# A change to a kernel

A Trainium2 kernel in Tile for eight cores. Each change is traced through the code before it is run; then its result is given, and at the end why.

## The inputs

From the reference program:

~~~python
D_MODEL = 1024
BATCH = 1
SEQ = 256
DEPTH = 2
N_A_LAYERS = DEPTH // 2
N_B_LAYERS = DEPTH - N_A_LAYERS
EPS = 1e-6
N_ADA = 6
MLSTM_HEADS = 4
MLSTM_QK_DIM = D_MODEL // (2 * MLSTM_HEADS)
MLSTM_V_DIM = D_MODEL // MLSTM_HEADS
MLSTM_CHUNK = 64
GATE_SOFTCAP = 15.0
MLSTM_QK_W = MLSTM_HEADS * MLSTM_QK_DIM
MLSTM_V_W = MLSTM_HEADS * MLSTM_V_DIM
MLSTM_PROJ = 2 * MLSTM_QK_W + MLSTM_V_W + D_MODEL + 2 * MLSTM_HEADS
FOX_HEADS = 8
FOX_HEAD_DIM = D_MODEL // FOX_HEADS
Q_BLOCK = 128
PEER_HEADS = 8
PEER_KEYS = 128
PEER_EXPERTS = PEER_KEYS * PEER_KEYS
PEER_QUERY_DIM = 256
PEER_HALF = PEER_QUERY_DIM // 2
PEER_TOPK = 16
PEER_TOKEN_CHUNK = 128
kernel_name = "yoco_mlstm_fox_peer_adaln"
F32 = jnp.float32
_drawn_inputs = setup_float32
def setup_float32(seed: int = 0) -> dict:
    key = jax.random.key(0)
    ks = jax.random.split(key, 26)
    D = D_MODEL
    s = D ** -0.5
    def nrm(k, shape, scale):
        return jax.random.normal(k, shape, F32) * scale
    def gain(k, shape):
        return 1.0 + 0.02 * jax.random.normal(k, shape, F32)
    return {
        "x": nrm(ks[0], (BATCH, SEQ, D), 1.0),
        "c": nrm(ks[1], (BATCH, D), 1.0),
        "ada_w": nrm(ks[2], (DEPTH, D, N_ADA * D), s),
        "ada_b": nrm(ks[3], (DEPTH, N_ADA * D), 0.02),
        "mix_norm": gain(ks[4], (DEPTH, D)),
        "ffn_norm": gain(ks[5], (DEPTH, D)),
        "a_w_in": nrm(ks[6], (N_A_LAYERS, D, MLSTM_PROJ), s),
        "a_b_i": nrm(ks[7], (N_A_LAYERS, MLSTM_HEADS), 0.1),
        "a_b_f": 3.0 + 3.0 * jax.random.uniform(ks[8], (N_A_LAYERS, MLSTM_HEADS), F32),
        "a_h_norm": gain(ks[9], (N_A_LAYERS, D)),
        "a_w_out": nrm(ks[10], (N_A_LAYERS, D, D), s),
        "kv_ada_w": nrm(ks[11], (D, 2 * D), s),
        "kv_ada_b": nrm(ks[12], (2 * D,), 0.02),
        "kv_norm": gain(ks[13], (D,)),
        "kv_w": nrm(ks[14], (D, 2 * D + FOX_HEADS), s),
        "kv_b_f": 2.0 + 0.5 * jax.random.normal(ks[15], (FOX_HEADS,), F32),
        "kv_k_norm": gain(ks[16], (FOX_HEAD_DIM,)),
        "b_w_qo": nrm(ks[17], (N_B_LAYERS, D, 2 * D), s),
        "b_q_norm": gain(ks[18], (N_B_LAYERS, FOX_HEAD_DIM)),
        "b_w_out": nrm(ks[19], (N_B_LAYERS, D, D), s),
        "peer_wq": nrm(ks[20], (DEPTH, D, PEER_HEADS * PEER_QUERY_DIM), s),
        "peer_subkeys": nrm(ks[21], (DEPTH, 2, PEER_KEYS, PEER_HALF), PEER_HALF ** -0.5),
        "peer_u": nrm(ks[22], (DEPTH, PEER_EXPERTS, D), s),
        "peer_v": nrm(ks[23], (DEPTH, PEER_EXPERTS, D), PEER_HEADS ** -0.5),
    }
def setup_float32(seed=0):
    import zlib
    import numpy as np
    out = dict(_drawn_inputs(seed))
    spreads = {}
    factors = {'a_b_i': 8.0,
     'a_h_norm': 3.208,
     'kv_ada_b': 4.393,
     'kv_norm': 6.573,
     'kv_k_norm': 7.718,
     'b_q_norm': 8.0}
    for name, (base, spread) in spreads.items():
        noise = np.random.default_rng([zlib.crc32(name.encode()), seed]).standard_normal(out[name].shape)
        drawn = base * np.exp(spread * noise) if base else spread * noise
        out[name] = __import__('jax').numpy.asarray(drawn.astype(out[name].dtype))
    for name, factor in factors.items():
        out[name] = (out[name] * factor).astype(out[name].dtype)
    return out
def setup_inputs():
    return {k: jnp.asarray(v).astype(jnp.bfloat16) for k, v in setup_float32(0).items()}
~~~

## The kernel

This version passes the check below. Parts that the changes do not touch are left out, as marked.

~~~python
import numpy as np
import concourse.bass as bass
import concourse.tile as tile
from concourse import mybir
F32 = mybir.dt.float32
BF = mybir.dt.bfloat16
U32 = mybir.dt.uint32
AF = mybir.ActivationFunctionType
OP = mybir.AluOpType
AX = mybir.AxisListType
EPS = 1e-6
T = 256
D = 1024
NEG = -1.0e30
ALL8 = ("core_a", "core_b", "hbm")
GROUPS = [list(range(8))]
def input_shard_spec():
    return {
        "peer_wq": (None, None, ALL8),
        "a_w_out": (None, None, ALL8),
        "b_w_out": (None, None, ALL8),
        "peer_u": (None, ALL8, None),
        "peer_v": (None, ALL8, None),
    }
def kernel(tc, ins, outs):
# ... lines 26 to 29 left out
    def ds(start, n):
        return bass.ds(start, n)
# ... lines 32 to 40 left out
    ):
        def bank(dtype=F32, n=512):
            return ps.tile([128, n], dtype, name="bank", tag="bank")
        def bankb(dtype=F32, n=512):
            return psb.tile([128, n], dtype, name="bankb", tag="bankb")
        def exchange(out_ap, in_ap, **kw):
            with tc.collective(replica_groups=GROUPS, shared_outs=[out_ap], sems=1) as cc:
                (recv,) = cc.sems
                inc = cc.remote_dma_broadcast_einops(out_ap, in_ap, remote_sem=recv, **kw)
                cc.wait_inc(recv, inc, acquire=[out_ap])
        SYNC = mybir.DependencyInfo(mybir.DependencyClass.Sync, mybir.DependencyReason.DATA)
        NOSYNC = mybir.DependencyInfo(mybir.DependencyClass.NoSync, mybir.DependencyReason.DATA)
        chain = [None]
        def load(out, in_, gate=None):
            i = sp.dma_start(out=out, in_=in_)
            if chain[0] is not None:
                tc.add_manual_dep(i.ins, chain[0].ins.name, NOSYNC, reason="order of the loads")
            if gate is not None:
                after(i, gate)
            chain[0] = i
            return i
        def after(later, earlier):
            tc.add_manual_dep(later.ins, earlier.ins.name, SYNC, reason="order of the transfers")
        act.preload_act_table_set("natural_log_exp_and_others")
        crow = cst.tile([8, 128], BF, name="crow")
        sp.dma_start(out=crow[:], in_=ins["c"].rearrange("a (k p) -> (a k) p", p=128))
        early = wts.tile([128, 16384], BF, name="early", tag="uT")
# ... lines 68 to 71 left out
        rows_a = cst.tile([2, 128], BF, name="rows_a")
# ... lines 73 to 76 left out
        rows = cst.tile([56, 128], BF, name="rows")
# ... lines 78 to 84 left out
        gb = cst.tile([1, 4], BF, name="gb")
# ... lines 86 to 91 left out
        ident = cst.tile([128, 128], BF, name="ident")
        identf = cst.tile([128, 128], F32, name="identf")
# ... lines 94 to 97 left out
        ones_ff = cst.tile([128, 128], F32, name="ones_ff")
        dve.memset(ones_ff[:], 1.0)
        epsc = cst.tile([128, 1], F32, name="epsc")
        dve.memset(epsc[:], EPS)
        maskT = cst.tile([128, 128], BF, name="maskT")
        maskQ = cst.tile([128, 128], BF, name="maskQ")
# ... lines 104 to 109 left out
        tri2 = cst.tile([128, 256], F32, name="tri2")
# ... lines 111 to 113 left out
        iota16 = cst.tile([128, 16], BF, name="iota16")
        pool.iota(iota16[:], pattern=[[1, 16]], base=0, channel_multiplier=0, allow_small_or_imprecise_dtypes=True)
        iota_j = cst.tile([128, 128, 16], BF, name="iota_j")
# ... lines 117 to 119 left out
        cf = cst.tile([128, 8], F32, name="cf")
        sg = cst.tile([128, 8], F32, name="sg")
# ... lines 122 to 127 left out
        def split3(dst, src, tmp_ap):
            for i in range(3):
                dve.tensor_copy(dst[:, :, i], src)
                if i < 2:
                    dve.tensor_tensor(src, src, dst[:, :, i], op=OP.subtract)
        csT = cst.tile([128, 8, 3], BF, name="csT")
        split3(csT, cf[:], sg)
        def matvec(blocks, nm):
            n = len(blocks)
            p = bank()
            for b, (sw, i) in enumerate(blocks):
                for k in range(8):
                    pe.matmul(p[:, b * 3:b * 3 + 3], lhsT=sw[:, k, i * 128:(i + 1) * 128], rhs=csT[:, k, :],
                              start=(k == 0), stop=(k == 7))
            def total():
                o = cst.tile([128, n], F32, name=nm)
                dve.tensor_reduce(o[:], p[:, 0:3 * n].rearrange("p (b i) -> p b i", i=3), axis=AX.X, op=OP.add)
                return o
            return total
        bcol = bank()
        pe.matmul(bcol[:, 0:2], lhsT=rows_a[:], rhs=ident[0:2, 0:2], start=True, stop=True)
        bA = cst.tile([128, 2], F32, name="bA")
# ... lines 150 to 152 left out
        modA = cst.tile([128, 8, 2], F32, name="modA")
        exchange(modA[:], modA_s[:], repeat="R p f -> S p R f")
        NW = 642
        w_in = wts.tile([128, 8, NW], BF, name="w_in", tag="wmix")
# ... lines 157 to 168 left out
        for l, nm in enumerate(("a_w_out", "b_w_out")):
            w = cst.tile([128, 8, 128], BF, name="w_out%d" % l)
            wout.append(w)
        def load_wout(l, nm):
            load(out=wout[l][:], in_=ins[nm][0].rearrange("(k p) n -> p k n", p=128))
        skr = [cst.tile([128, 2, 128], BF, name="skr%d" % l) for l in range(2)]
        def load_wq(l):
            load(out=skr[l][:], in_=ins["peer_subkeys"][l].rearrange("h k d -> k h d"))
            w = wts.tile([128, 8, 256], BF, name="wq", tag="wq")
            load(out=w[:], in_=ins["peer_wq"][l].rearrange("(k p) n -> p k n", p=128))
            return w
        def load_v(l, gate):
            w = wts.tile([128, 16, D], BF, name="vw", tag="vw")
            for q in range(4):
                load(w[:, q * 4:q * 4 + 4, :],
                     ins["peer_v"][l, q * 512:(q + 1) * 512, :].rearrange("(k p) n -> p k n", p=128), gate)
            return w
        def load_u(l):
            src = ins["peer_u"][l].rearrange("(k p) n -> p k n", p=128)
            w = wts.tile([128, 16, D], BF, name="us0", tag="vw")
            def part(qs, gate=None):
                for q in qs:
                    load(w[:, q * 4:q * 4 + 4, :], src[:, q * 4:q * 4 + 4, :], gate)
            return w, part, [w[:, i, :] for i in range(16)]
        def load_u1(qs, res, gate):
            src = ins["peer_u"][1].rearrange("(k p) n -> p k n", p=128)
            for q in qs:
                if q % 4 < 2:
                    w = stg.tile([128, 2, D], BF, name="us", tag="stage")
                elif q % 4 == 2:
                    big = st.tile([128, 4, D], BF, name="usb", tag="hb")
                    w = big[:, 0:2]
                else:
                    w = big[:, 2:4]
                load(w[:, :, :], src[:, q * 2:q * 2 + 2, :], gate)
                res += [w[:, 0, :], w[:, 1, :]]
# ... lines 205 to 208 left out
        xT0 = st.tile([128, 8, T], BF, name="xT0", tag="xs")
# ... lines 210 to 215 left out
        ssx = tmp.tile([128, 2], F32, name="ssx", tag="ssx", bufs=1)
        for tb in range(2):
            sqx = st.tile([128, D], F32, name="sqx%d" % tb, tag=("hb", "za")[tb])
# ... lines 219 to 223 left out
        def rstd(dst, src, n):
            i = act.activation(dst, src, AF.Ln, scale=1.0 / n, bias=epsc[:])
            act.activation(dst, dst, AF.Exp, scale=-0.5)
            return i
        rstd(ssx[:], ssx[:], D)
        r0p = bank()
        for tb in range(2):
            dg = tmp.tile([128, 128], F32, name="dg", tag="dg")
            dve.tensor_scalar(dg[:], identf[:], ssx[:, tb:tb + 1], None, op0=OP.mult)
            pe.matmul(r0p[:, tb * 128:(tb + 1) * 128], lhsT=ones_ff[:], rhs=dg[:], start=True, stop=True)
        r0 = tmp.tile([128, T], F32, name="r0", tag="rstd")
        dve.tensor_copy(r0[:], r0p[:, 0:T])
# ... lines 236 to 238 left out
        xh0 = st.tile([128, 8, T], F32, name="xh0", tag="hb")
# ... lines 240 to 243 left out
        cols = cst.tile([128, 56], F32, name="cols")
        act.copy(cols[:], pcol[:, 0:56])
        late = {}
        def gaincol(name, gain, sc):
            a = cst.tile([128, 8], F32, name=name)
            late[name] = dve.scalar_tensor_tensor(a[:], in0=sc, scalar=1.0, in1=gain, op0=OP.add, op1=OP.mult)
            return a
        modA_f = modA[:].rearrange("p r f -> p (r f)")
        A_m0, sh_m0 = gaincol("A_m0", cols[:, 0:8], modA_f[:, 8:16]), modA_f[:, 0:8]
        xnhl = st.tile([128, 2, 8, T], BF, name="xnhl", tag="xn2")
        for k in range(8):
            x32 = tmp.tile([128, T], F32, name="x32", tag="x32")
# ... lines 256 to 259 left out
        def shift_out(wf, sh3, nm, m=128):
            p = bank()
            for k in range(8):
                pe.matmul(p[0:m, 0:3], lhsT=wf(k), rhs=sh3[:, k, :], start=(k == 0), stop=(k == 7))
            o = cst.tile([128, 1], F32, name=nm)
            o3 = tmp.tile([128, 3], F32, name="o3", tag="o3", bufs=1)
            act.activation(o3[0:m, :], p[0:m, 0:3], AF.Copy, accum_out=o[0:m, :])
            return o
        def proj3(dst, w, c0, l0, x, part):
            a, b, c = ((w[0], 0, c0), (w[0], 1, c0), (w[1], 0, l0))[part]
            for k in range(8):
                pe.matmul(dst, lhsT=a[:, k, c:c + 128], rhs=x[:, k, b, :], start=(part == 0 and k == 0),
                          stop=(part == 2 and k == 7))
        def publish(xo, window=None, pre=None):
            hl = tmp.tile([128, 2, T], BF, name="hl", tag="hl", bufs=1)
            act.copy(hl[:, 0, :], xo[:])
            sqo = tmp.tile([128, T], F32, name="sqo", tag="sqk")
            act.activation(sqo[:], xo[:], AF.Square, scale=D ** -0.5)
            dve.tensor_tensor(hl[:, 1, :], xo[:], hl[:, 0, :], op=OP.subtract)
            xall = st.tile([128, 8, 2, T], BF, name="xall", tag="xall")
# ... lines 280 to 283 left out
            ssr = tmp.tile([1, T], F32, name="ssr", tag="ssr", bufs=1)
            act.copy(ssr[:], prow_[0:1, 0:T])
            ssall = tmp.tile([8, T], F32, name="ssall", tag="ssall", bufs=1)
# ... lines 287 to 294 left out
            def columns():
                pr = bank()
                for tb in range(2):
                    pe.matmul(pr[:, tb:tb + 1], lhsT=ssall[:, tb * 128:(tb + 1) * 128], rhs=ones_ff[0:8, 0:1], start=True, stop=True)
                rcol = tmp.tile([128, 2], F32, name="rcol", tag="rcol")
                rstd(rcol[:], pr[:, 0:2], 1)
                return rcol
            def rows_():
                pr = bank()
                pe.matmul(pr[:, 0:T], lhsT=ones_ff[0:8, :], rhs=ssall[:], start=True, stop=True)
                r = tmp.tile([128, T], F32, name="rstd", tag="rstd")
                rstd(r[:], pr[:, 0:T], 1)
                return r
            return xall, columns, rows_
        def softplus_neg(src_ps, nm):
            t = tmp.tile([128, T], F32, name=nm, tag="sgt", bufs=1)
            dve.tensor_scalar(t[:], src_ps, -1.0, 40.0, op0=OP.mult, op1=OP.min)
            act.activation(t[:], t[:], AF.Exp)
            act.activation(t[:], t[:], AF.Ln, bias=1.0)
            return t
        def mix_out(zhl, nterm, w):
            zall = st.tile([128, 8, nterm, T], BF, name="zall", tag="za")
            exchange(zall[:], zhl[:, 0:nterm, :], repeat="R p h f -> S p R h f")
            def finish(gi, xo):
                py = bank()
                n = 0
                for k in range(8):
                    for b in range(nterm):
                        pe.matmul(py[:, 0:T], lhsT=w[:, k, :], rhs=zall[:, k, b, :], start=(n == 0), stop=(n == 8 * nterm - 1))
                        n += 1
                xo2 = tmp.tile([128, T], F32, name="xo2", tag="xown")
                dve.scalar_tensor_tensor(xo2[:], in0=py[:, 0:T], scalar=gown[:, gi:gi + 1], in1=xo[:], op0=OP.mult, op1=OP.add)
                return xo2
            return finish
        class PrepU:
            def __init__(self, us):
                self.us, self.n, self.t, self.pts, self.uT = us, 0, 0, [], None
            def tr(self, n):
                while self.t < n:
                    pt = bankb(BF, 1024)
                    for k in range(8):
                        pe.transpose(pt[:, k * 128:(k + 1) * 128], self.us[self.t][:, k * 128:(k + 1) * 128], ident[:])
                    self.pts.append(pt)
                    self.t += 1
            def ev(self, eng=(0, 1, 0), m=99):
                if self.uT is None:
                    self.uT = wts.tile([128, 8, 2048], BF, name="uT", tag="uT")
                now, self.pts = self.pts[:m], self.pts[m:]
                for pt in now:
                    i = self.n
                    (dve.tensor_copy, act.copy)[eng[i % len(eng)]](
                        self.uT[:, :, i * 128:(i + 1) * 128], pt[:].rearrange("p (k e) -> p k e", k=8))
                    self.n += 1
            def to(self, n, eng=(0, 1, 0)):
                self.ev(eng)
                while self.n < n:
                    self.tr(self.n + 1)
                    self.ev(eng)
        class PrepWk:
            def __init__(self, l, wq_t):
                self.l, self.wq_t = l, wq_t
                self.skT = cst.tile([128, 2, 128], BF, name="skT%d" % l)
                self.skTf = tmp.tile([128, 2, 128], F32, name="skTf", tag="skTf", bufs=1)
                pt = bankb(BF, 1024)
                for p in range(2):
                    pe.transpose(pt[:, p * 128:(p + 1) * 128], skr[l][:, p, :], ident[:])
                dve.tensor_copy(self.skT[:], pt[:, 0:256].rearrange("p (a k) -> p a k", a=2))
                self.wqT = tmp.tile([128, 2, D], BF, name="wqT", tag="oi", bufs=1)
                for p in range(2):
                    pt = bankb(BF, 1024)
                    for k in range(8):
                        pe.transpose(pt[:, k * 128:(k + 1) * 128], wq_t[:, k, p * 128:(p + 1) * 128], ident[:])
                    (dve.tensor_copy if p else act.copy)(self.wqT[:, p, :], pt[:])
            def scale(self, A):
                l = self.l
                pwarm = bankb()
                self.hi = wts.tile([128, 8, 256], BF, name="wk_hi%d" % l, tag="wk_hi")
                self.lo = wts.tile([128, 8, 256], BF, name="wk_lo%d" % l, tag="wk_lo") if l == 0 else None
                for k in range(8):
                    pb = bank()
                    for p in range(2):
                        pe.matmul(pb[:, p * 128:(p + 1) * 128], lhsT=self.wqT[:, p, k * 128:(k + 1) * 128], rhs=self.skT[:, p, :],
                                  start=True, stop=True)
                    if self.lo is None and k % 2:
                        dve.tensor_scalar(self.hi[:, k, :], pb[:, 0:256], A[:, k:k + 1], None, op0=OP.mult)
                    else:
                        act.activation(self.hi[:, k, :], pb[:, 0:256], AF.Identity, scale=A[:, k:k + 1])
                    if self.lo is not None:
                        if k < 6:
                            warm(1, pwarm)
                        dve.scalar_tensor_tensor(self.lo[:, k, :], in0=pb[:, 0:256], scalar=A[:, k:k + 1], in1=self.hi[:, k, :],
                                                 op0=OP.mult, op1=OP.subtract)
            def const(self, sh3):
                self.cbc = cst.tile([128, 256], F32, name="cbc%d" % self.l)
                dve.tensor_copy(self.skTf[:], self.skT[:])
                p = bank()
                for h in range(2):
                    for k in range(8):
                        pe.matmul(p[:, h * 3:h * 3 + 3], lhsT=self.wq_t[:, k, h * 128:(h + 1) * 128], rhs=sh3[:, k, :],
                                  start=(k == 0), stop=(k == 7))
                yield
                c = tmp.tile([128, 2], F32, name="cq", tag="cq", bufs=1)
                dve.tensor_reduce(c[:], p[:, 0:6].rearrange("p (h i) -> p h i", i=3), axis=AX.X, op=OP.add)
                pc = bank()
                for h in range(2):
                    cb = tmp.tile([128, 128], F32, name="cb", tag="dg")
                    dve.tensor_copy(cb[:], c[:, h:h + 1].to_broadcast([128, 128]))
                    if h == 0:
                        yield
                    pe.matmul(pc[:, h * 128:(h + 1) * 128], lhsT=cb[:], rhs=self.skTf[:, h, :], start=True, stop=True)
                yield dve.tensor_copy(self.cbc[:], pc[:, 0:256])
        def warm(n, pwarm):
            for i in range(n):
                pe.matmul(pwarm[:, 0:512], lhsT=ident[:], rhs=iota_j[:, 0:32, :], start=True, stop=True)
        def zipped(*gens):
            gens = list(gens)
            while gens:
                gens = [g for g in gens if next(g, "end") != "end"]
        def peer(l, xo, wk, U, vw, A, sh, gi, window=None, pre=None, fill=None, fill_y=None, idle=None):
            xall, columns, rows_ = publish(xo, window, pre)
            hi, lo, cbc = wk.hi, wk.lo, wk.cbc
            s = tmp.tile([128, 2, 256], F32, name="s", tag="s", bufs=1)
            terms = ((hi, 0), (hi, 1), (lo, 0)) if l == 0 else ((hi, 0),)
            top = tmp.tile([128, 2, 2, 16], F32, name="top", tag="top", bufs=1)
            topi = tmp.tile([128, 2, 2, 16], U32, name="topi", tag="topi", bufs=1)
            best = tmp.tile([128, 2, 16], F32, name="best", tag="best", bufs=1)
            posi = tmp.tile([128, 2, 16], U32, name="posi", tag="posi", bufs=1)
            pk = tmp.tile([128, 3, 2, 16], F32, name="pk", tag="pk", bufs=1)
            pos_u = tmp.tile([128, 2, 2, 16], U32, name="pos_u", tag="pos_u", bufs=1)
            pos_b = tmp.tile([128, 2, 2, 16], BF, name="pos_b", tag="pos_b", bufs=1)
            top_b = tmp.tile([128, 2, 2, 16], BF, name="top_b", tag="top_b", bufs=1)
            def top16(vals, out, outi, w):
                dve.max(out[:, 0:8], vals)
                yield
                rest = tmp.tile([128, w], F32, name="rest", tag="rest" if w == 256 else "resth", bufs=1 if w == 256 else 3)
                dve.match_replace(rest[:], out[:, 0:8], vals, -3.0e38)
                yield
                dve.max_index(outi[:, 0:8], out[:, 0:8], vals)
                yield
                dve.max(out[:, 8:16], rest[:])
                yield
                dve.max_index(outi[:, 8:16], out[:, 8:16], rest[:])
                yield
            def half(tb, p):
                return top16(s[:, tb, p * 128:(p + 1) * 128], top[:, tb, p, :], topi[:, tb, p, :], 128)
            def pairs(tb):
                cand = tmp.tile([128, 16, 16], F32, name="cand", tag="cand", bufs=1)
                dve.tensor_tensor(cand[:], top[:, tb, 0, :].unsqueeze(2).to_broadcast([128, 16, 16]),
                                  top[:, tb, 1, :].unsqueeze(1).to_broadcast([128, 16, 16]), op=OP.add)
                yield
                yield from top16(cand[:].rearrange("p a b -> p (a b)"), best[:, tb, :], posi[:, tb, :], 256)
            def lookup(tb, eng):
                dve.tensor_scalar(pos_u[:, 0, tb], posi[:, tb], 4, None, op0=OP.logical_shift_right)
                yield
                dve.tensor_scalar(pos_u[:, 1, tb], posi[:, tb], 15, None, op0=OP.bitwise_and)
                yield
                eng.tensor_copy(top_b[:, tb], topi[:, tb])
                yield
                dve.tensor_copy(pos_b[:, :, tb], pos_u[:, :, tb])
                yield
                ohs = []
                for a in range(2):
                    oh = tmp.tile([128, 16, 16], BF, name="oh", tag="oh")
                    dve.tensor_tensor(oh[:], pos_b[:, a, tb, :].unsqueeze(2).to_broadcast([128, 16, 16]),
                                      iota16[:].unsqueeze(1).to_broadcast([128, 16, 16]), op=OP.is_equal)
                    ohs.append(oh)
                    yield
                for a in range(2):
                    (dve if a else eng).tensor_tensor(ohs[a][:], ohs[a][:], top_b[:, tb, a, :].unsqueeze(1).to_broadcast([128, 16, 16]),
                                                      op=OP.mult)
                    yield
                if eng is not dve:
                    for n in (8, 4, 2):
                        eng.tensor_tensor(ohs[0][:, :, 0:n], ohs[0][:, :, 0:n], ohs[0][:, :, n:2 * n], op=OP.add)
                    eng.tensor_tensor(pk[:, 0, tb, :], ohs[0][:, :, 0], ohs[0][:, :, 1], op=OP.add)
                for a in range(0 if eng is dve else 1, 2):
                    dve.tensor_reduce(pk[:, a, tb, :], ohs[a][:], axis=AX.X, op=OP.add)
                    yield
            gt = tmp.tile([128, 2, 16], F32, name="gt", tag="gt", bufs=1)
            zs = tmp.tile([128, 2], F32, name="zs", tag="zs", bufs=1)
            pscs = []
            for tb in range(2):
                psc = bank()
                pscs.append(psc)
                n = 0
                for w, b in terms:
                    for k in range(8):
                        pe.matmul(psc[:, 0:256], lhsT=xall[:, k, b, tb * 128:(tb + 1) * 128], rhs=w[:, k, :],
                                  start=(n == 0), stop=(n == 8 * len(terms) - 1))
                        n += 1
                    if tb == 0 and n == 8 * min(len(terms), 2):
                        rcol, r = columns(), rows_()
            act.preload_act_table_set("gelu_and_others")
            def scores(tb):
                return dve.scalar_tensor_tensor(s[:, tb, :], in0=pscs[tb][:, 0:256], scalar=rcol[:, tb:tb + 1], in1=cbc[:],
                                                op0=OP.mult, op1=OP.add)
            g_s = scores(0)
            zipped(half(0, 0), half(0, 1))
            scores(1)
            if l == 0:
                vw = load_v(0, g_s)
            U.tr(16)
            xn = st.tile([128, 8, T], BF, name="xn", tag="xs")
            for k in range(8):
                xk_ = tmp.tile([128, T], F32, name="xk_", tag="sqk")
                pool.tensor_tensor(xk_[:], xall[:, k, 0, :], r[:], op=OP.mult)
                act.activation(xn[:, k, :], xk_[:], AF.Identity, scale=A[:, k:k + 1], bias=sh[:, k:k + 1])
                if k in (0, 2, 4):
                    U.ev((1,), 1)
            ab = st.tile([128, 16, T], BF, name="ab", tag="hb")
            pwarm = bank()
            warm(4, pwarm)
            def dense(i2):
                U.to(i2 * 2 + 2, (1,))
                pa = bankb()
                for ii in range(2):
                    i = i2 * 2 + ii
                    for k in range(8):
                        pe.matmul(pa[:, ii * T:(ii + 1) * T], lhsT=U.uT[:, k, i * 128:(i + 1) * 128], rhs=xn[:, k, :],
                                  start=(k == 0), stop=(k == 7))
                act.activation(ab[:, i2 * 2:i2 * 2 + 2, :], pa[:].rearrange("p (a t) -> p a t", a=2), AF.Gelu)
            n_exp, n_pk, n_g = 2 - l, 4, 6
            for i2 in range(n_exp):
                dense(i2)
            zipped(pairs(0), half(1, 0), half(1, 1))
            look = lookup(0, pool)
            zipped(look, look, pairs(1))
            dve.tensor_tensor(gt[:], best[:], best[:, :, 0:1].to_broadcast([128, 2, 16]), op=OP.subtract)
            act.activation(gt[:], gt[:], AF.Tanh, scale=0.5)
            def gate():
                den = tmp.tile([128, 2, 16], F32, name="den", tag="den", bufs=1)
                for i in range(3):
                    yield
                dve.tensor_scalar(den[:], gt[:], -1.0, 1.0, op0=OP.mult, op1=OP.add)
                yield
                dve.reciprocal(den[:], den[:])
                yield
                dve.scalar_tensor_tensor(gt[:], in0=gt[:], scalar=1.0, in1=den[:], op0=OP.add, op1=OP.mult)
                yield
                dve.tensor_reduce(zs[:], gt[:], axis=AX.X, op=OP.add)
                yield
                dve.reciprocal(zs[:], zs[:])
                yield
                dve.tensor_tensor(pk[:, 2], gt[:], zs[:].unsqueeze(2).to_broadcast([128, 2, 16]), op=OP.mult)
            zipped(lookup(1, dve), gate())
            for i2 in range(n_exp, n_pk):
                dense(i2)
            pkT = bank()
            pkT2 = bank()
            for a in range(3):
                for tb in range(2):
                    dst = pkT if a < 2 else pkT2
                    pe.transpose(dst[0:16, ((a % 2) * 2 + tb) * 128:((a % 2) * 2 + tb + 1) * 128], pk[:, a, tb, :], identf[:])
            pks = tmp.tile([16, 3, T], BF, name="pks", tag="pks", bufs=1)
            dve.tensor_copy(pks[:, 0], pkT[0:16, 0:T])
            act.copy(pks[:, 1], pkT[0:16, T:2 * T])
            dve.tensor_copy(pks[:, 2], pkT2[0:16, 0:T])
            sel = tmp.tile([128, 3, 32], BF, name="sel", tag="sel", bufs=1)
            exchange(sel[:], pks[:], rearrange="R p a (S f) -> S (R p) a f", sizes={"S": 8})
            for i2 in range(n_pk, n_g):
                dense(i2)
            hb = st.tile([128, 2, 16, 128], BF, name="hb", tag="xn2")
            xo2 = tmp.tile([128, T], F32, name="xo2", tag="xown")
            gs2 = st.tile([128, 2, 8, 16, 16], BF, name="gs2", tag="za")
            gr2 = st.tile([128, 2, 8, 16, 16], BF, name="gr2", tag="xall")
            ypart2 = st.tile([128, 2, 8, 128], BF, name="ypart2", tag="xs")
            def onehot(nm, a, t0):
                o = tmp.tile([128, 128, 16], BF, name=nm, tag=nm, bufs=2 if nm == "oj" else 1)
                dve.tensor_tensor(o[:], sel[:, a, t0:t0 + 16].unsqueeze(1).to_broadcast([128, 128, 16]), iota_j[:],
                                  op=OP.is_equal)
                return o
            def gated(o, t0):
                dve.tensor_tensor(o[:], o[:], sel[:, 2, t0:t0 + 16].unsqueeze(1).to_broadcast([128, 128, 16]), op=OP.mult)
            def gates(hf, oj, oi):
                gs = gs2[:, hf]
                for t4 in range(4):
                    pg = bank()
                    for t in range(4):
                        pe.matmul(pg[:, t * 128:(t + 1) * 128], lhsT=oj[:, :, t4 * 4 + t], rhs=oi[:, :, t4 * 4 + t],
                                  start=True, stop=True)
                    dst = gs.rearrange("p s i t -> p (s i) t")[:, :, t4 * 4:t4 * 4 + 4]
                    src = pg[:].rearrange("p (t i) -> p i t", t=4)
                    (dve.tensor_copy if hf and t4 % 2 == 0 else act.copy)(dst, src)
                exchange(gr2[:, hf], gs, rearrange="R p S i t -> S p R i t")
            oj0, oi0 = onehot("oj", 1, 0), onehot("oi", 0, 0)
            gated(oi0, 0)
            oj1 = onehot("oj", 1, 16)
            gates(0, oj0, oi0)
            dense(6)
            oi1 = onehot("oi", 0, 16)
            gated(oi1, 16)
            abv = ab[:].rearrange("p i (r t) -> p i r t", r=8)
            def product(hf, i4):
                late["hb"] = dve.tensor_tensor(hb[:, hf, i4 * 4:i4 * 4 + 4, :].rearrange("p i (r t) -> p i r t", r=8),
                                  gr2[:, hf, :, i4 * 4:i4 * 4 + 4, :].rearrange("p r i t -> p i r t"),
                                  abv[:, i4 * 4:i4 * 4 + 4, :, hf * 16:hf * 16 + 16], op=OP.mult)
            for i4 in range(3):
                product(0, i4)
            gates(1, oj1, oi1)
            dense(7)
            if idle is not None:
                idle()
            product(0, 3)
            for i4 in range(4):
                product(1, i4)
            yrs = []
            for hf in range(2):
# ... lines 602 to 610 left out
                yrecv = st.tile([128, 8, 128], BF, name="yrecv", tag="yr", bufs=2)
# ... lines 612 to 632 left out
        gbf = cst.tile([1, 4], F32, name="gbf")
        dve.tensor_copy(gbf[:, 0:3], gb[:, 0:3])
        gbc = cst.tile([128, 4], F32, name="gbc")
# ... lines 636 to 643 left out
        qT = tmp.tile([128, T], F32, name="qT", tag="qT", bufs=1)
        kT = tmp.tile([128, T], F32, name="kT", tag="kT", bufs=1)
        act.activation(qT[:], pq[:, 0:T], AF.Copy, scale=128.0 ** -0.5)
        dve.tensor_copy(kT[:], pk_[:, 0:T])
        G4 = tmp.tile([128, 2, 2], F32, name="G4", tag="G4", bufs=1)
        dve.tensor_tensor(G4[:], pgt[:, 0:4].rearrange("p (b c) -> p b c", b=2), gbc[:, 0:2].unsqueeze(1).to_broadcast([128, 2, 2]), op=OP.add)
        dve.tensor_scalar(G4[:], G4[:], 300.0, None, op0=OP.min)
        act.activation(G4[:], G4[:], AF.Exp, scale=2.0 / 15.0)
# ... lines 652 to 654 left out
        spc = tmp.tile([128, 2], F32, name="spc", tag="spc", bufs=1)
        act.activation(spc[:], G4[:, :, 1], AF.Exp, scale=-1.0)
        act.activation(spc[:], spc[:], AF.Ln, bias=1.0)
        spb = tmp.tile([128, 2, 128], F32, name="spb", tag="spb", bufs=1)
        dve.tensor_copy(spb[:], spc[:].unsqueeze(2).to_broadcast([128, 2, 128]))
        vS = tmp.tile([128, 2, 256], F32, name="vS", tag="s", bufs=1)
        def value(sb):
            pv = bank()
            for b in range(2):
                for k in range(8):
                    pe.matmul(pv[:, 0:256], lhsT=xnhl[:, b, k, sb * 128:(sb + 1) * 128], rhs=w_in[:, k, 256:512],
                              start=(b == 0 and k == 0), stop=(b == 1 and k == 7))
            (act.copy if sb else dve.tensor_copy)(vS[:, sb, :], pv[:, 0:256])
# ... lines 668 to 679 left out
        R = st.tile([1, 3, T], F32, name="R", tag="hb")
# ... lines 681 to 683 left out
        acol = tmp.tile([128, 2], F32, name="acol", tag="acol", bufs=1)
        act.copy(acol[:], pac[:, 0:2])
        value(1)
        Pm = tmp.tile([128, 2, T], F32, name="Pm", tag="Pm", bufs=1)
# ... lines 688 to 693 left out
        for sb in range(2):
# ... lines 695 to 699 left out
            W = tmp.tile([128, T], F32, name="W", tag="W", bufs=1)
# ... lines 701 to 706 left out
        floor_b = tmp.tile([128, T], F32, name="floor_b", tag="cand", bufs=1)
# ... lines 708 to 718 left out
        Dn = tmp.tile([128, T], F32, name="Dn", tag="rest", bufs=1)
# ... lines 720 to 722 left out
        nsq = tmp.tile([128, 2, T], F32, name="nsq", tag="oj")
        act.activation(nsq[:, 0, :], pnum[:, 0:T], AF.Square)
        n2 = tmp.tile([128, T], F32, name="n2", tag="x32")
# ... lines 726 to 736 left out
        act.activation(Dn[:], Dn[:], AF.Exp, scale=-1.0)
        wk0 = PrepWk(0, wq0)
        z32 = tmp.tile([128, T], F32, name="z32", tag="x32")
        z = tmp.tile([128, 2, T], BF, name="z", tag="z", bufs=1)
        dve.scalar_tensor_tensor(z32[:], in0=pnum[:, 0:T], scalar=cols[:, 40:41], in1=Dn[:], op0=OP.mult, op1=OP.mult)
        act.copy(z[:, 0, :], z32[:])
        g_z = dve.tensor_tensor(z[:, 1, :], z32[:], z[:, 0, :], op=OP.subtract)
        modB_s = modB_f()
        g_modB = dve.tensor_tensor(modB_s[:], modB_s[:], cols[:, 44:56], op=OP.add)
        modB = cst.tile([128, 8, 12], F32, name="modB")
        exchange(modB[:], modB_s[:], repeat="R p f -> S p R f")
        U0 = PrepU(us0)
        x1_out = mix_out(z, 2, wout[0])
        U0.to(5)
        mod0 = cst.tile([128, 32], F32, name="mod0")
        mod1 = cst.tile([128, 48], F32, name="mod1")
        modk = cst.tile([128, 16], F32, name="modk")
        dve.tensor_copy(mod0[:].rearrange("p (r f) -> p r f", r=8), modB[:, :, 0:4])
        dve.tensor_copy(mod1[:].rearrange("p (r f) -> p r f", r=8), modB[:, :, 4:10])
        dve.tensor_copy(modk[:].rearrange("p (r f) -> p r f", r=8), modB[:, :, 10:12])
        A_f0, sh_f0 = gaincol("A_f0", cols[:, 16:24], mod0[:, 16:24]), mod0[:, 8:16]
        us0_load((3,), late["A_f0"])
        wk0.scale(A_f0)
        gown = cst.tile([128, 4], F32, name="gown")
        for i, g in enumerate((mod0[:, 0:8], mod0[:, 24:32], mod1[:, 16:24], mod1[:, 40:48])):
            dve.tensor_copy(gown[:, i:i + 1], g[:, ds(vpid, 1)])
        xo0 = tmp.tile([128, T], F32, name="xo0", tag="xown")
        dve.tensor_copy(xo0[:], xT0[:, ds(vpid, 1), :].rearrange("p a t -> p (a t)"))
        A_m1, A_f1, A_kv = [cst.tile([128, 8], F32, name=nm) for nm in ("A_m1", "A_f1", "A_kv")]
        sh_m1, sh_f1, sh_kv = mod1[:, 0:8], mod1[:, 24:32], modk[:, 0:8]
        s32 = tmp.tile([128, 4, 8], F32, name="s32", tag="s32", bufs=1)
        sh3 = cst.tile([128, 4, 8, 3], BF, name="sh3")
        sh3_f0, sh3_m1, sh3_f1, sh3_kv = sh3[:, 0], sh3[:, 1], sh3[:, 2], sh3[:, 3]
        def more_mods():
            for o, gain, sc in ((A_m1, cols[:, 8:16], mod1[:, 8:16]), (A_f1, cols[:, 24:32], mod1[:, 32:40]),
                                (A_kv, cols[:, 32:40], modk[:, 8:16])):
                dve.scalar_tensor_tensor(o[:], in0=sc, scalar=1.0, in1=gain, op0=OP.add, op1=OP.mult)
            for i, sh in enumerate((sh_f0, sh_m1, sh_f1, sh_kv)):
                dve.tensor_copy(s32[:, i, :], sh)
            split3(sh3[:].rearrange("p a b c -> p (a b) c"), s32[:].rearrange("p a b -> p (a b)"), None)
        more_mods()
        x1 = x1_out(0, xo0)
        def loads0(gate):
            wf = wts.tile([128, 8, 514], BF, name="wf", tag="wmix")
            ksrc = ins["kv_w"].rearrange("(k p) n -> p k n", p=128)
            qsrc = ins["b_w_qo"][0].rearrange("(k p) n -> p k n", p=128)
            for n0, src, c, n in ((0, ksrc, pid * 128, 128), (128, ksrc, pid * 128 + 1024, 128), (256, ksrc, pid + 2048, 1),
                                  (258, qsrc, pid * 128, 128), (386, qsrc, pid * 128 + 1024, 128)):
                load(wf[:, :, n0:n0 + n], src[:, :, ds(c, n)], gate)
            load_wout(1, "b_w_out")
            late["wq1"] = load_wq(1)
            late["U1"] = PrepU([])
            late["wf"] = wf
        def fill0(step):
            wf = late["wf"]
            if step == 0:
                load_u1(range(8), late["U1"].us, late["hb"])
                late["fhi"] = wts.tile([128, 8, 514], BF, name="fhi", tag="fhi")
                late["flo"] = wts.tile([128, 8, 256], BF, name="flo", tag="wk_lo")
            for k in range(step * 2, step * 2 + 2):
                for c0, c1, A, l0 in ((0, 257, A_kv, 0), (258, 514, A_m1, 128)):
                    act.activation(late["fhi"][:, k, c0:c1], wf[:, k, c0:c1], AF.Identity, scale=A[:, k:k + 1])
                    dve.scalar_tensor_tensor(late["flo"][:, k, l0:l0 + 128], in0=wf[:, k, c0:c0 + 128], scalar=A[:, k:k + 1],
                                             in1=late["fhi"][:, k, c0:c0 + 128], op0=OP.mult, op1=OP.subtract)
        def idle0():
            wf = late["wf"]
            wsl = lambda c0, n=128: (lambda k: wf[:, k, c0:c0 + n])
            late["c_f"] = shift_out(wsl(256, 1), sh3_kv, "c_f", 1)
            late["c"] = [shift_out(wsl(0), sh3_kv, "c_k"), shift_out(wsl(258), sh3_m1, "c_q"),
                         shift_out(wsl(128), sh3_kv, "c_v"), shift_out(wsl(386), sh3_m1, "c_o")]
        def fill_y0():
            c_f = late["c_f"]
            fb = cst.tile([1, 1], F32, name="fb")
            dve.tensor_tensor(fb[:], c_f[0:1, :], gbf[0:1, 2:3], op=OP.add)
            pfb = bank()
            pe.matmul(pfb[:, 0:1], lhsT=ones_ff[0:1, 0:128], rhs=fb[:], start=True, stop=True)
            late["wk1"] = PrepWk(1, late["wq1"])
            late["U1"].to(2)
            late["fbc"] = cst.tile([128, 1], F32, name="fbc")
            dve.tensor_copy(late["fbc"][:], pfb[:, 0:1])
        def window0():
            c = wk0.const(sh3_f0)
            next(c)
            next(c)
            U0.to(9, (0,))
            loads0(next(c))
            U0.to(13)
        x2 = peer(0, x1, wk0, U0, None, A_f0, sh_f0, 1, window=window0, pre=lambda: U0.tr(8), fill=fill0, idle=idle0, fill_y=fill_y0)
        U1 = late["U1"]
        fhi, flo = late["fhi"], late["flo"]
        c_k, c_q, c_v, c_o = late["c"]
        xall, columns, rows_ = publish(x2, lambda: U1.to(8), lambda: U1.tr(5))
        def proj1(dst, c0):
            for k in range(8):
                pe.matmul(dst, lhsT=fhi[:, k, c0:c0 + 128], rhs=xall[:, k, 0, :], start=(k == 0), stop=(k == 7))
        pfk, pfq = bank(), bank()
        for part in range(3):
            proj3(pfk[:, 0:T], (fhi, flo), 0, 0, xall, part)
            if part == 1:
                rcol1, r1 = columns(), rows_()
        pf = bank()
        for tb in range(2):
            for k in range(8):
                pe.matmul(pf[:, tb:tb + 1], lhsT=xall[:, k, 0, tb * 128:(tb + 1) * 128], rhs=fhi[:, k, 256:257],
                          start=(k == 0), stop=(k == 7))
        for part in range(3):
            proj3(pfq[:, 0:T], (fhi, flo), 258, 128, xall, part)
        def head_in(nm, pp, cc_):
            o32 = tmp.tile([128, T], F32, name=nm, tag={"fk": "kT", "fq": "qT"}[nm], bufs=1)
            i = dve.tensor_tensor(o32[:], pp[:, 0:T], r1[:], op=OP.mult)
            sq = tmp.tile([128, T], F32, name="sqh", tag="sqk")
            act.activation(sq[:], o32[:], AF.Square, bias=cc_[:, 0:1])
            dve.tensor_scalar(o32[:], o32[:], cc_[:, 0:1], None, op0=OP.add)
            return o32, sq, i
        def head_norm(o32, sq, gcol, sc):
            pms = bank()
            pe.matmul(pms[:, 0:T], lhsT=ones_ff[:], rhs=sq[:], start=True, stop=True)
            gc = cst.tile([128, 1], F32, name="gc%d" % gcol)
            dve.tensor_scalar(gc[:], cols[:, gcol:gcol + 1], sc, None, op0=OP.mult)
            rr = tmp.tile([128, T], F32, name="rstd", tag="rstd")
            rstd(rr[:], pms[:, 0:T], 128)
            def scale():
                dve.scalar_tensor_tensor(o32[:], in0=o32[:], scalar=gc[:, 0:1], in1=rr[:], op0=OP.mult, op1=OP.mult)
            return scale
        fk, sqk, g_v = head_in("fk", pfk, c_k)
        vw1 = load_v(1, g_v)
        f0 = tmp.tile([128, 2], F32, name="f0", tag="f0", bufs=1)
        f1 = tmp.tile([128, 2], F32, name="f1", tag="spc", bufs=1)
        dve.tensor_tensor(f0[:], pf[:, 0:2], rcol1[:], op=OP.mult)
        dve.tensor_scalar(f0[:], f0[:], late["fbc"][:, 0:1], None, op0=OP.add)
        act.activation(f1[:], f0[:], AF.Abs)
        act.activation(f1[:], f1[:], AF.Exp, scale=-1.0)
        act.activation(f1[:], f1[:], AF.Ln, bias=1.0)
        dve.tensor_scalar(f0[:], f0[:], 0.0, None, op0=OP.min)
        dve.tensor_tensor(f1[:], f1[:], f0[:], op=OP.subtract)
        fbb = tmp.tile([128, 2, 128], F32, name="fbb", tag="spb", bufs=1)
        dve.tensor_copy(fbb[:], f1[:].unsqueeze(2).to_broadcast([128, 2, 128]))
        scale_k = head_norm(fk, sqk, 43, 1.0)
        fq, sqq, _ = head_in("fq", pfq, c_q)
        scale_k()
        pv = bank()
        proj1(pv[:, 0:T], 128)
        scale_q = head_norm(fq, sqq, 41, 128.0 ** -0.5)
        vT = tmp.tile([128, T], BF, name="vT", tag="vT", bufs=1)
        v32 = tmp.tile([128, T], F32, name="v32", tag="x32")
        dve.tensor_tensor(v32[:], pv[:, 0:T], r1[:], op=OP.mult)
        dve.tensor_scalar(vT[:], v32[:], c_v[:, 0:1], None, op0=OP.add)
        scale_q()
        po = bank()
        proj1(po[:, 0:T], 386)
        pSs = []
        for tb in range(2):
            n = (tb + 1) * 128
            pS = bank()
            pe.matmul(pS[:, 0:n], lhsT=fbb[:, 0, :], rhs=tri2[:, 0:n], start=True, stop=False)
            if tb:
                pe.matmul(pS[:, 128:T], lhsT=fbb[:, 1, :], rhs=tri2[:, 0:128], start=False, stop=False)
            pe.matmul(pS[:, tb * 128:n], lhsT=ident[:], rhs=maskQ[:], start=False, stop=False)
            pSs.append(pS)
        fv = tmp.tile([128, 2, 128], BF, name="fv", tag="fv", bufs=1)
        pvt = bankb(BF, 1024)
        for sb in range(2):
            pe.transpose(pvt[:, sb * 128:(sb + 1) * 128], vT[:, sb * 128:(sb + 1) * 128], ident[:])
        act.copy(fv[:], pvt[:, 0:256].rearrange("p (a e) -> p a e", a=2))
        for tb in range(2):
            n = (tb + 1) * 128
            pe.matmul(pSs[tb][:, 0:n], lhsT=fq[:, tb * 128:(tb + 1) * 128], rhs=fk[:, 0:n], start=False, stop=True)
        PT = tmp.tile([128, 2, T], BF, name="PT1", tag="Pm", bufs=1)
        mx = tmp.tile([128, 2], F32, name="mx", tag="mx")
        sm = tmp.tile([128, 2], F32, name="sm", tag="sm")
        Ps = [tmp.tile([128, T], BF, name="P", tag="P") for tb in range(2)]
        o32 = tmp.tile([128, T], F32, name="o32", tag="x32")
        lo = tmp.tile([128, T], F32, name="lo1", tag="sgt", bufs=1)
# ... lines 910 to 933 left out
        z1 = tmp.tile([128, 2, T], BF, name="z1", tag="z", bufs=1)
# ... lines 935 to 937 left out
        wk1.scale(A_f1)
        U1.to(10, (0,))
        x3 = x3_out(2, x2)
        def window1():
            c = wk1.const(sh3_f1)
            next(c)
            next(c)
            U1.ev()
            next(c)
            U1.to(15)
        x4 = peer(1, x3, wk1, U1, vw1, A_f1, sh_f1, 3, window=window1, pre=lambda: U1.tr(13))
        fin_s = tmp.tile([128, 2, 128], BF, name="fin_s", tag="fin_s", bufs=1)
        pfin = bank()
# ... lines 951 to 953 left out
        fin = st.tile([128, 2, 8, 128], BF, name="fin", tag="xs")
# ... lines 955 to 957 left out
~~~

## The check

Each version is built for the chip and then run in the instruction-level simulator with its race detector on. The run must end, and the outputs must be finite and agree with the reference within bounds. A version can fail by a data race, a semaphore race, a deadlock, NaN or inf, wrong values, a read of memory that it has not written, or a refusal by the build. The simulator fills memory that was never written with NaN and refuses most reads of bytes that still belong to an earlier tile. Tile gives a tile its slot at its first write; tiles of one tag take their slots in the order in which the code first writes them, while other ready work may be reordered; a deadlock over slots is found when the kernel is built.

## Change 1, to the kernel above

~~~diff
--- before.py
+++ after.py
@@ -396,12 +396,12 @@
                 c = tmp.tile([128, 2], F32, name="cq", tag="cq", bufs=1)
                 dve.tensor_reduce(c[:], p[:, 0:6].rearrange("p (h i) -> p h i", i=3), axis=AX.X, op=OP.add)
                 pc = bank()
+                cbs = [tmp.tile([128, 128], F32, name="cb", tag="dg") for h in range(2)]
                 for h in range(2):
-                    cb = tmp.tile([128, 128], F32, name="cb", tag="dg")
-                    dve.tensor_copy(cb[:], c[:, h:h + 1].to_broadcast([128, 128]))
-                    if h == 0:
-                        yield
-                    pe.matmul(pc[:, h * 128:(h + 1) * 128], lhsT=cb[:], rhs=self.skTf[:, h, :], start=True, stop=True)
+                    dve.tensor_copy(cbs[h][:], c[:, h:h + 1].to_broadcast([128, 128]))
+                for h in range(2):
+                    pe.matmul(pc[:, h * 128:(h + 1) * 128], lhsT=cbs[h][:], rhs=self.skTf[:, h, :], start=True, stop=True)
+                yield
                 yield dve.tensor_copy(self.cbc[:], pc[:, 0:256])
         def warm(n, pwarm):
             for i in range(n):
@@ -493,13 +493,13 @@
             scores(1)
             if l == 0:
                 vw = load_v(0, g_s)
-            U.tr(16)
+            U.tr(15)
             xn = st.tile([128, 8, T], BF, name="xn", tag="xs")
             for k in range(8):
                 xk_ = tmp.tile([128, T], F32, name="xk_", tag="sqk")
                 pool.tensor_tensor(xk_[:], xall[:, k, 0, :], r[:], op=OP.mult)
                 act.activation(xn[:, k, :], xk_[:], AF.Identity, scale=A[:, k:k + 1], bias=sh[:, k:k + 1])
-                if k in (0, 2, 4):
+                if k in (3, 5, 7):
                     U.ev((1,), 1)
             ab = st.tile([128, 16, T], BF, name="ab", tag="hb")
             pwarm = bank()
@@ -512,6 +512,8 @@
                     for k in range(8):
                         pe.matmul(pa[:, ii * T:(ii + 1) * T], lhsT=U.uT[:, k, i * 128:(i + 1) * 128], rhs=xn[:, k, :],
                                   start=(k == 0), stop=(k == 7))
+                        if i == 0:
+                            warm(1, pwarm)
                 act.activation(ab[:, i2 * 2:i2 * 2 + 2, :], pa[:].rearrange("p (a t) -> p a t", a=2), AF.Gelu)
             n_exp, n_pk, n_g = 2 - l, 4, 6
             for i2 in range(n_exp):
@@ -817,10 +819,12 @@
         def window0():
             c = wk0.const(sh3_f0)
             next(c)
+            warm(3, bank())
             next(c)
-            U0.to(9, (0,))
+            U0.ev((0, 1, 1))
+            U0.tr(9)
             loads0(next(c))
-            U0.to(13)
+            U0.to(12)
         x2 = peer(0, x1, wk0, U0, None, A_f0, sh_f0, 1, window=window0, pre=lambda: U0.tr(8), fill=fill0, idle=idle0, fill_y=fill_y0)
         U1 = late["U1"]
         fhi, flo = late["fhi"], late["flo"]
~~~

### Trace

1. The hunks, in the diff's order.
 - `PrepWk.const`: both `cb` tiles (tmp, tag "dg", 512 B per partition each) are made and written first, then both matmuls go into `pc`; the second `yield` moves after them.
 - `peer`: `U.tr(16)` becomes `U.tr(15)`. It touches the transpose counter `t`, the tag "bankb" and the reads of `U.us[15]`.
 - `peer`: the single evacuations move from k = 0, 2, 4 to k = 3, 5, 7.
 - `dense`: for `i == 0`, one `warm` matmul into `pwarm` follows each of the eight k matmuls.
 - `window0`: `warm(3, bank())` is added. `U0.to(9, (0,))` becomes `U0.ev((0, 1, 1))` and `U0.tr(9)`, and `U0.to(13)` becomes `U0.to(12)`.

2. `const`. Do the callers still get three values from the generator? The yields are: after the `p` matmuls, after the two `pc` matmuls, and `yield dve.tensor_copy(self.cbc[:], ...)`. `window0` calls next three times and passes the third value to `loads0`, which is still that copy. `window1` also calls it three times. Both halves of `pc` are written before the copy.

3. "dg" slots. The second `cb` is written before the first matmul in the code. With two slots both fit. With one slot, the second copy on VectorE waits for the h = 0 matmul, which needs only the first `cb`, `skTf` and `pc`. None of these waits for the second copy, so there is no cycle either way.

4. `warm(3, bank())`: `ident` and `iota_j[:, 0:32, :]` supply 512 bf16 columns, and the output is 512 fp32, one 2 KiB bank. The tile is never read, so it is free after the third matmul. `p` of `const` lies in another bank. The operands were both written in the prologue (partly left out) and are those of the existing `warm(4, pwarm)`.

5. `warm(1, pwarm)` inside `dense(0)`. Could its `start=True` clear the accumulation in `pa`? The Trainium skill's PSUM page limits that clear to the 2 KiB bank of the output and the quadrants written. `pwarm` comes from tag "bank" and `pa` from "bankb", and two live tiles do not share a bank. `pwarm` exists before the first `dense(0)`, since `n_exp` is 2 or 1. It ends there, before `pkT` is needed.

6. Layer 0 counters. Before `peer`, `U0.to(5)` gives n = t = 5. `pre` gives t = 8, three tiles pending. `ev((0,1,1))` gives n = 8, and `tr(9)` leaves one pending. `to(12)` evacuates it and ends with n = t = 12. `U.tr(15)` makes three pending (12, 13, 14), the same number as the earlier 13, 14, 15. The three `ev((1,), 1)` calls bring n to 15. `dense(0)` to `dense(6)` ask for 2 to 14 and find 15. `dense(7)` asks for 16, so it transposes `us[15]` and evacuates it before its matmuls read columns 1920 to 2047 of `uT`. Every column is written before it is read.

7. Layer 0 slots: what does the late read of `us0[15]` hold? `us0` has tag "vw", as does the tile of `load_v(0, g_s)`. If that tag has one slot, the `vw` loads wait until the transpose in `dense(7)`. That transpose needs a "bankb" slot after the `pa` tiles of `dense(0..6)`, which the Gelus into `ab` free. No Gelu needs `vw`; its matmuls come after the products (left out). The next chained loads, those of `load_u1`, are also gated on `late["hb"]`, after `dense(7)`. The load is later, with no cycle shown.

8. Layer 1 counters. `U1.to(10)`, then `pre` gives t = 13; `window1` runs `ev()` to n = 13 and `to(15)` to n = t = 15. `U.tr(15)` now does nothing, and the three `ev` calls find `pts` empty, which is harmless. The transpose of `us[15]` moves to `dense(7)`, where the version before made it ahead of every `dense`.

9. Which tile is `us[15]` in layer 1? `load_u1(range(8))` appends two entries per q. For q = 6, `q % 4 == 2`: `big = st.tile([128, 4, D], BF, name="usb", tag="hb")`, with `us[12]` and `us[13]` in `big[:, 0:2]`. For q = 7, `w = big[:, 2:4]` gives `us[14]` and `us[15]`. So the last `usb` tile, 8 KiB in tag "hb", stays live until the transpose of `us[15]`.

10. Who needs "hb" next? `ab = st.tile([128, 16, T], BF, name="ab", tag="hb")`, also 8 KiB, first written by the Gelu of `dense(0)`. Slot order in the tag: `ab` of layer 0, `usb` for q = 2, `usb` for q = 6, `ab` of layer 1.

11. How many slots has "hb"? The pool line is left out. Printed signs: in `st`, `yrecv` asks for `bufs=2` explicitly, which is needed only if the default is not 2. `sqx0` and `sqx1` are put under the separate tags "hb" and "za" rather than sharing one. `load_u1` is gated on `late["hb"]`, the last product that reads layer 0's `ab`, which fits `usb` reusing that very slot. All three point to one slot.

12. One slot, followed through. The Gelu of layer 1's `dense(0)` waits for release of the second `usb`. The release waits for all its readers, including the transpose of `us[15]` in `dense(7)`. That transpose writes a new `pt` in tag "bankb", whose first write comes after the `pa` tiles of `dense(0)` to `dense(6)`. Each `pa` is released only by its Gelu into `ab`. PSUM has eight banks shared by `ps` and `psb`, and `pkT` and `pkT2` alone take two of `ps` at once, so seven `pa` plus the `pt` cannot all be live.

13. Can reordering break it? Tiles of one tag are first written in code order, so `pt` cannot overtake `pa` of `dense(1)` and on. Also, `gates` and the products before `dense(7)` need `ab` for `product(0, i4)`. The cycle is: Gelu 0 → slot "hb" → transpose of `us[15]` → slot "bankb" → Gelu 0. In the passing code the transpose comes from `U.tr(16)` before the first `pa`, so it closed there.

14. With two slots in "hb", `ab` would take the first `usb`'s slot, whose readers `us[4..7]` end in `publish(x2)`, and no cycle would arise. That is the only way out, and step 11 speaks against it.

15. Weighing: the values, the counters and the accumulation groups hold. The fault is the last transpose of layer 1 moved behind the Gelus that need its source's slot. It does not depend on timing, and a cycle over slots is found when the kernel is built. Forecast: deadlock.

Verdict before the run: it deadlocks (chance of passing: 8 in 100).

### Result

The version deadlocked.

~~~text
concourse.bass_interp.DeadlockException: Deadlock detected!
Tile ab_2215 (needed by I-2246, InstActivation from kernel.py::517) is waiting for a slot of tag 'hb' of pool 'st' (bufs=1); all of that tag's slots are held by usb_1528.
Tile bankb_2347 (needed by I-2348, InstMatmult from kernel.py::513) is waiting for a slot of tag 'bankb' (without tag= or offset=, a tile's tag is its name) of pool 'psb' (bufs=3); all of that tag's slots are held by bankb_2221, bankb_2311, bankb_2329.
If the tiles on a line above must be live at the same time, raise bufs= for their tag or give some of them another tag.
Core 0, ins I-2291, InstActivation from kernel.py::525 deadlocked waiting for instruction I-2246, InstActivation from kernel.py::517 to start in instruction I-2291
Core 0, ins I-2297, InstTensorScalarPtr from kernel.py::530 deadlocked waiting for instruction I-2291, InstActivation from kernel.py::525 to complete in instruction I-2297
Core 0, ins I-2299, InstTensorTensor from kernel.py::458 deadlocked waiting for instruction I-2297, InstTensorScalarPtr from kernel.py::530 to start in instruction I-2299
Core 0, ins I-2300, InstReciprocal from kernel.py::532 deadlocked waiting for instruction I-2297, InstTensorScalarPtr from kernel.py::530 to complete in instruction I-2300
Core 0, ins I-2300, InstReciprocal from kernel.py::532 deadlocked waiting for instruction I-2299, InstTensorTensor from kernel.py::458 to start in instruction I-2300
Core 0, ins I-2302, InstTensorTensor from kernel.py::458 deadlocked waiting for instruction I-2299, InstTensorTensor from kernel.py::458 to start in instruction I-2302
Core 0, ins I-2302, InstTensorTensor from kernel.py::458 deadlocked waiting for instruction I-2300, InstReciprocal from kernel.py::532 to start in instruction I-2302
Core 0, ins I-2303, InstTensorScalarPtr from kernel.py::534 deadlocked waiting for instruction I-2300, InstReciprocal from kernel.py::532 to complete in instruction I-2303
[cut]
~~~

## Trying a fix

Steps 12 and 13 found this fault. `ab_2215` is layer 1's `ab`, `usb_1528` holds `us[15]`, and 'hb' has bufs=1. The 'bankb' holders (bufs=3) are the `pa` tiles of `dense(0)` to `dense(2)`; `dense(3)` already lacks a slot. Layer 1 must transpose `us[15]` before `dense(0)`.

~~~diff
--- before.py
+++ after.py
@@ -494,5 +494,5 @@
             if l == 0:
                 vw = load_v(0, g_s)
-            U.tr(15)
+            U.tr(15 + l)
             xn = st.tile([128, 8, T], BF, name="xn", tag="xs")
             for k in range(8):
~~~

Layer 1 again transposes `us[15]` before its first `pa`, which releases `usb` for `ab`; one tile is pending and the `ev` at k = 3 takes it. Layer 0 keeps `tr(15)`: three tiles pending fit the three slots, where 16 would make four. Its late `us0[15]` passed slot assignment, since the message stops in layer 1. The risk left is a fault in left-out code after `dense(0)` of layer 1, or in values, which the deadlock hid. Chance of passing: 90 in 100.

The patched version passed the check.

The run confirms that with `U.tr(15 + l)` both layers pass the check; the patched version was not run on a chip. The patch cures the fault for the check and gives up only the late transpose in layer 1; layer 0 keeps `tr(15)`. "Layer 1 must transpose `us[15]` before `dense(0)`" is too strict: from the printed lines, a place after `dense(0)` would also do while a 'bankb' slot is free. The hunks were not tested singly.

## Why change 1 failed

The deciding rule is the stated one: a tag's tiles are first written in code order, each once a slot of the tag is free. The slot counts come from the message. In the kernel before the change, `U.tr(16)` put the last read of the last `usb` ahead of every `pa` of layer 1, so the slot of `ab` never depended on a slot of "bankb" that only a Gelu into `ab` frees.

On a chip. The build stops while the instructions are being ordered, so no program exists and nothing reaches a chip.

The trace in hindsight. The forecast was right, by the true cause. Steps 9, 10, 12 and 13 decided it.

Step 10's list, "Slot order in the tag: `ab` of layer 0, `usb` for q = 2, `usb` for q = 6, `ab` of layer 1", holds from layer 0's `ab` on; it leaves out `sqx0`, `xh0` and `R`, which take "hb" earlier.

Step 11 inferred one slot from signs, the pool line being left out; the message settles bufs=1 and closes step 14's way out. Step 12 bounded "bankb" only by eight banks; the message gives three slots. Step 13 is false in that `gates` needs `ab`: it reads the one-hot tiles and writes `gs2`, and only `product` reads `ab`. Its closing "so it closed there" is false if it means the cycle: before the change no cycle closes.

Step 7's argument for layer 0 is borne out: the patched version still transposes `us0[15]` in `dense(7)` there, and it passed.

To carry over. When a change postpones the last read of a staged tile, check which later tile takes its slot, and whether the postponed read needs a slot of another tag that is freed only after that later tile is written.
